# A change to a kernel

A Trainium2 kernel in Tile for eight cores. Each change is traced through the code before it is run; then its result is given, and at the end why.

## The inputs

From the reference program:

~~~python
D_MODEL = 2048
BATCH = 1
SEQ = 256
DEPTH = 1
BW = D_MODEL // 4
N_BRANCH = 3
HG_HEADS = 4
HG_DIM = BW // HG_HEADS
HG_CHUNK = 16
S5_GROUP = 16
S5_GROUPS = BW // S5_GROUP
S5_STATE = 64
DT_MIN = 0.001
DT_MAX = 0.1
SB_HEADS = 4
SB_DIM = BW // SB_HEADS
SB_BLOCK = 128
D_FF = 256 * ((8 * D_MODEL // 3 + 255) // 256)
CONV_W = 3
EPS = 1e-6
IN_COLS = 8 * BW + N_BRANCH * D_MODEL
kernel_name = "hybrid_hgrn2_s5_stickbreak_block"
_drawn_inputs = setup_float32
def setup_float32(seed: int = 0) -> dict:
    key = jax.random.key(0)
    ks = jax.random.split(key, 24)
    f32 = jnp.float32
    nrm = lambda k, shape, s: jax.random.normal(k, shape, f32) * s
    gain = lambda k, shape: 1.0 + 0.02 * jax.random.normal(k, shape, f32)
    return {
        "x": nrm(ks[0], (BATCH, SEQ, D_MODEL), 1.0),
        "w_in": nrm(ks[1], (DEPTH, D_MODEL, IN_COLS), D_MODEL ** -0.5),
        "norm_mix_g": gain(ks[2], (DEPTH, D_MODEL)),
        "hg_lb_logits": nrm(ks[3], (DEPTH, BW), 0.1),
        "hg_norm_g": gain(ks[4], (DEPTH, BW)),
        "s5_a_re": -0.5 + nrm(ks[5], (DEPTH, S5_GROUPS, S5_STATE), 0.01),
        "s5_a_im": math.pi * jnp.arange(S5_STATE, dtype=f32) + nrm(ks[6], (DEPTH, S5_GROUPS, S5_STATE), 0.01),
        "s5_b_re": nrm(ks[7], (DEPTH, S5_GROUPS, S5_STATE, S5_GROUP), (2 * S5_GROUP) ** -0.5),
        "s5_b_im": nrm(ks[8], (DEPTH, S5_GROUPS, S5_STATE, S5_GROUP), (2 * S5_GROUP) ** -0.5),
        "s5_c_re": nrm(ks[9], (DEPTH, S5_GROUPS, S5_GROUP, S5_STATE), (2 * S5_STATE) ** -0.5),
        "s5_c_im": nrm(ks[10], (DEPTH, S5_GROUPS, S5_GROUP, S5_STATE), (2 * S5_STATE) ** -0.5),
        "s5_d": nrm(ks[11], (DEPTH, BW), 1.0),
        "s5_log_dt": jax.random.uniform(ks[12], (DEPTH, S5_GROUPS), f32, math.log(DT_MIN), math.log(DT_MAX)),
        "s5_w_glu": nrm(ks[13], (DEPTH, BW, 2 * BW), BW ** -0.5),
        "sb_q_g": gain(ks[14], (DEPTH, SB_DIM)),
        "sb_k_g": gain(ks[15], (DEPTH, SB_DIM)),
        "w_branch": nrm(ks[16], (DEPTH, N_BRANCH, BW, D_MODEL), BW ** -0.5),
        "w_out": nrm(ks[17], (DEPTH, D_MODEL, D_MODEL), D_MODEL ** -0.5),
        "norm_ffn_g": gain(ks[18], (DEPTH, D_MODEL)),
        "w_up": nrm(ks[19], (DEPTH, D_MODEL, 2 * D_FF), D_MODEL ** -0.5),
        "conv_w": nrm(ks[20], (DEPTH, CONV_W, 2 * D_FF), CONV_W ** -0.5),
        "w_down": nrm(ks[21], (DEPTH, D_FF, D_MODEL), D_FF ** -0.5),
    }
def setup_float32(seed=0):
    import zlib
    import numpy as np
    out = dict(_drawn_inputs(seed))
    spreads = {}
    factors = {'norm_mix_g': 3.145,
     'hg_norm_g': 8.0,
     's5_a_re': 64.0,
     's5_a_im': 45.656,
     's5_b_re': 64.0,
     's5_b_im': 63.28,
     's5_c_re': 63.4,
     's5_c_im': 64.0,
     's5_log_dt': 46.64,
     'sb_q_g': 24.622,
     'sb_k_g': 26.676,
     'norm_ffn_g': 11.202}
    for name, (base, spread) in spreads.items():
        noise = np.random.default_rng([zlib.crc32(name.encode()), seed]).standard_normal(out[name].shape)
        drawn = base * np.exp(spread * noise) if base else spread * noise
        out[name] = __import__('jax').numpy.asarray(drawn.astype(out[name].dtype))
    for name, factor in factors.items():
        out[name] = (out[name] * factor).astype(out[name].dtype)
    return out
def setup_inputs():
    return {k: jnp.asarray(v).astype(jnp.bfloat16) for k, v in setup_float32(0).items()}
~~~

## The kernel

This version passes the check below. Parts that the changes do not touch are left out, as marked.

~~~python
import math
import ml_dtypes
import numpy as np
import concourse.bass as bass
import concourse.tile as tile
from concourse import mybir
F32 = mybir.dt.float32
BF = mybir.dt.bfloat16
AF = mybir.ActivationFunctionType
OP = mybir.AluOpType
ALL8 = ("core_a", "core_b", "hbm")
HEADS = ("core_a", "core_b")
EPS = 1e-6
def input_shard_spec():
    return {
        "norm_ffn_g": (None, ALL8),
        "hg_norm_g": (None, HEADS),
        "s5_a_re": (None, ALL8, None),
        "s5_a_im": (None, ALL8, None),
# ... lines 20 to 23 left out
        "s5_d": (None, ALL8),
        "s5_log_dt": (None, ALL8),
# ... lines 26 to 30 left out
def _tables():
    b = ml_dtypes.bfloat16
    ident = np.eye(128, dtype=np.float32)
# ... lines 34 to 36 left out
    for h in LEVELS:
        same = (s // (2 * h)) == (t // (2 * h))
        masks.append(same & ((s % (2 * h)) < h) & ((t % (2 * h)) >= h))
        late = ((t % (2 * h)) >= h) & ((s % (2 * h)) >= h) & (s <= t)
        early = ((t % (2 * h)) < h) & ((s % (2 * h)) < h) & (s > t)
        spans.append(same & (late | early))
    masks.append(s == t)
    spans.append(s <= t)
    spans.append(s > t)
    masks = np.stack(masks, axis=1).astype(np.float32).reshape(128, 1024)
    spans = np.stack(spans, axis=1).astype(np.float32).reshape(128, 1152)
    strict = (s < t).astype(np.float32)
    tri = (s >= t).astype(np.float32)
# ... lines 50 to 56 left out
    bfa = ident.astype(b)
    bfc = np.concatenate([masks, spans, strict, tri], axis=1).astype(b)
    f32c = np.concatenate([gm.reshape(128, 8), gmc, np.tile(np.arange(256, dtype=np.float32), (128, 1))], axis=1)
    jt = np.stack([np.zeros((128, 1), np.float32), np.ones((128, 1), np.float32)])
    return bfa, bfc, f32c, jt
def kernel(tc, ins, outs):
    nc = tc.nc
    out = outs[0]
    G = [list(range(8))]
    PE, ACT, DVE, POOL, SP = nc.tensor, nc.scalar, nc.vector, nc.gpsimd, nc.sync
    bfa_np, bfc_np, f32c_np, jt_np = _tables()
    bfa_d = nc.inline_tensor(bfa_np, name="bfa")
    bfc_d = nc.inline_tensor(bfc_np, name="bfc")
# ... lines 70 to 75 stand in the diff
    from contextlib import ExitStack
    with ExitStack() as es:
        W = es.enter_context(tc.sbuf_pool(name="w", bufs=1))
        S = es.enter_context(tc.sbuf_pool(name="s", bufs=1))
        PS = es.enter_context(tc.psum_pool(name="ps", bufs=6))
        PG = es.enter_context(tc.psum_pool(name="pg", bufs=2))
        def ps(dt=F32, n=512):
            return PS.tile([128, n], dt, name="ps", tag="ps")
        def pg(dt=F32, n=512):
            return PG.tile([128, n], dt, name="pg", tag="pg")
        def sm(name, n=2):
            return S.tile([128, n], F32, name=name)
        def allgather(dst, src, pat, stream):
            with tc.collective(replica_groups=G, shared_outs=[dst], sems=1, stream=stream) as cc:
                (recv,) = cc.sems
                inc = cc.remote_dma_broadcast_einops(dst, src, remote_sem=recv, repeat=pat)
                cc.wait_inc(recv, inc, acquire=[dst])
        def alltoall(dst, src, pat, stream):
            with tc.collective(replica_groups=G, shared_outs=[dst], sems=1, stream=stream) as cc:
                (recv,) = cc.sems
                inc = cc.remote_dma_broadcast_einops(dst, src, remote_sem=recv, rearrange=pat)
                cc.wait_inc(recv, inc, acquire=[dst])
        chain = []
        def wdma(dst, src, depth=3):
            i = SP.dma_start(out=dst, in_=src)
            if len(chain) >= depth:
# ... lines 102 to 122 stand in the diff
        w_in = ins["w_in"]
        w_su = W.tile([128, 16, 64], BF, name="w_su")
        wdma(w_su[:], w_in[0, :, bass.ds(2048 + pid * 64, 64)].rearrange("(k p) c -> p k c", p=128), 9)
        w_pj = W.tile([128, 16, 512], BF, name="w_pj", tag="w_pj")
        for q4 in range(4):
            wdma(
# ... lines 129 to 150 stand in the diff
        ones_t, ones = ones, ones[:]
        POOL.memset(ones, 1.0)
        identf = W.tile([128, 128], F32, name="identf")
        identf_t, identf = identf, identf[:]
        POOL.tensor_copy(identf, ident)
        w_glu = W.tile([64, 8, 2, 128], BF, name="w_glu")
        for gu in range(2):
            wdma(
                w_glu[:, :, gu],
                ins["s5_w_glu"][0, :, bass.ds(gu * 512 + hd * 128, 128)].rearrange("(r p) c -> p r c", p=64),
            )
        bfc = W.tile([128, bfc_np.shape[1]], BF, name="bfc")
        wdma(bfc[:], bfc_d[:, :])
        masks, spans, strict, trib = bfc[:, 0:1024], bfc[:, 1024:2176], bfc[:, 2176:2304], bfc[:, 2304:2432]
        w_ga = []
        for b in range(3):
            t = W.tile([128, 16, 256], BF, name=f"w_ga{b}", tag=f"w_ga{b}")
            for q2 in range(2):
                wdma(
# ... lines 170 to 172 left out
            w_ga.append(t)
        w_br = W.tile([128, 12, 256], BF, name="w_br")
        for q2 in range(2):
            wdma(
                w_br[:, 6 * q2 : 6 * q2 + 6],
                ins["w_branch"][0].rearrange("b (k p) c -> p (b k) c", p=128)[:, 6 * q2 : 6 * q2 + 6],
            )
        xcol = W.tile([128, 2, 256], BF, name="xcol")
        wdma(xcol[:], x[0, :, bass.ds(pid * 256, 256)].rearrange("(h p) c -> p h c", p=128))
        w_o = W.tile([128, 16, 256], BF, name="w_o")
        for q2 in range(2):
            wdma(w_o[:, 8 * q2 : 8 * q2 + 8], ins["w_out"][0, 1024 * q2 : 1024 * q2 + 1024].rearrange("(k p) c -> p k c", p=128))
        w_upA = W.tile([128, 16, 640], BF, name="w_upA")
        w_upB = W.tile([128, 16, 768], BF, name="w_upB")
        def upload(dst, c0, n, src, pieces):
            st = 16 // pieces
            for q in range(pieces):
                wdma(
                    dst[:, st * q : st * q + st, c0 : c0 + n],
                    ins["w_up"][0, 128 * st * q : 128 * st * q + 128 * st, bass.ds(src + pid * 704, n)].rearrange("(k p) c -> p k c", p=128),
# ... lines 193 to 197 left out
        upload(w_upB, 384, 384, 5632 + 320, 4)
        POOL.dma_start(out=prow2[0:2], in_=ins["norm_ffn_g"][0].rearrange("(r c) -> r c", c=128))
        cw = ins["conv_w"]
        for gu in range(2):
            for t in range(3):
                POOL.dma_start(
                    out=prow2[2 + 15 * gu + 5 * t : 7 + 15 * gu + 5 * t],
                    in_=cw[0, t, bass.ds(gu * 5632 + pid * 704 + 64, 640)].rearrange("(i c) -> i c", c=128),
# ... lines 206 to 217 stand in the diff
        for c in range(2):
            for h in range(2):
                pt = ps(BF, 1024)
                for k in range(8):
                    PE.transpose(pt[:, 128 * k : 128 * k + 128], x_sb[:, h, 1024 * c + 128 * k : 1024 * c + 128 * k + 128], ident)
                DVE.tensor_tensor(
                    hT[:, 8 * c : 8 * c + 5, 128 * h : 128 * h + 128],
                    pt[:, 0:640].rearrange("p (k t) -> p k t", k=5),
                    mixg[:, 8 * c : 8 * c + 5].unsqueeze(2).to_broadcast([128, 5, 128]),
                    OP.mult,
                )
                for k in range(5, 8):
                    ACT.activation(
                        hT[:, 8 * c + k, 128 * h : 128 * h + 128],
                        pt[:, 128 * k : 128 * k + 128],
                        AF.Copy,
                        scale=mixg[:, 8 * c + k : 8 * c + k + 1],
                    )
        dtt, mag, th, tau = sm("dtt"), sm("mag"), sm("th"), sm("tau")
        ldx = S.tile([1, 4, 64], BF, name="ldx")
        DVE.tensor_copy(ldx[:], ldt[:].unsqueeze(2).to_broadcast([1, 4, 64]))
        one1 = S.tile([1, 1], BF, name="one1")
        DVE.memset(one1[:], 1.0)
# ... lines 241 to 250 stand in the diff
        DVE.tensor_scalar(rnd[:], tau[:], MAGIC, MAGIC, OP.add, OP.subtract)
# ... lines 252 to 257 stand in the diff
            DVE.tensor_scalar(turns[:, 0, i], tvec, tau[:, i : i + 1], 0.25, OP.mult, OP.add)
# ... lines 259 to 268 stand in the diff
        DVE.tensor_tensor(ni[:], mag[:], cs1[:, 2:4], OP.mult)
        DVE.tensor_tensor(den[:], lr, lr, OP.mult)
        DVE.tensor_tensor(tmp[:], li, li, OP.mult)
        DVE.tensor_tensor(den[:], den[:], tmp[:], OP.add)
        DVE.reciprocal(rden[:], den[:])
        t2 = sm("t2")
        DVE.tensor_tensor(zr[:], nr[:], lr, OP.mult)
        DVE.tensor_tensor(t2[:], ni[:], li, OP.mult)
        DVE.tensor_tensor(zr[:], zr[:], t2[:], OP.add)
        DVE.tensor_tensor(zr[:], zr[:], rden[:], OP.mult)
        t3 = sm("t3")
        DVE.tensor_tensor(zi[:], ni[:], lr, OP.mult)
        DVE.tensor_tensor(t3[:], nr[:], li, OP.mult)
        DVE.tensor_tensor(zi[:], zi[:], t3[:], OP.subtract)
# ... lines 283 to 293 stand in the diff
        for ri in range(2):
            for i in range(2):
                DVE.tensor_tensor(
                    be[:, ri, i],
                    bb[:, ri, i].unsqueeze(1).to_broadcast([128, 4, 16]),
                    gm[:, i].unsqueeze(2).to_broadcast([128, 4, 16]),
                    OP.mult,
# ... lines 301 to 307 stand in the diff
                OP.mult,
            )
# ... lines 310 to 366 stand in the diff
            ACT.copy(snd[:, 2 * h + 1, 0:128], snd[:, 2 * h, 128:256])
            ACT.copy(snd[:, 2 * h + 1, 128:256], snd[:, 2 * h, 0:128])
        rv = W.tile([128, 8, 256], F32, name="rv", tag="rv")
        alltoall(rv[:], snd[:], "R p S f -> S p R f", "pj")
        p_P, p_Q = ps(), ps()
        for i in range(2):
            PE.matmul(p_P[:, 256 * i : 256 * i + 256], lhsT=bT[:, 0, i], rhs=uT[:], start=True, stop=True)
            PE.matmul(p_Q[:, 256 * i : 256 * i + 256], lhsT=bT[:, 1, i], rhs=uT[:], start=True, stop=True)
        s5t = W.tile([128, 8, 512], BF, name="s5t", tag="x_sb")
# ... lines 376 to 378 left out
        cosT = cs[:, 0].rearrange("p a t -> p (a t)")
        sinT = cs[:, 1].rearrange("p a t -> p (a t)")
# ... lines 381 to 384 left out
        DVE.tensor_tensor(vr, m1, m2, OP.add)
        DVE.tensor_tensor(vi, m3, m4, OP.subtract)
        yr, yi = Pb, Qb
        DVE.tensor_tensor_scan(yr, rb[:], vr, 0.0, OP.mult, OP.add)
        DVE.tensor_tensor_scan(yi, rb[:], vi, 0.0, OP.mult, OP.add)
        prods = []
        for n_, (a_, t_, ci) in enumerate(((yr, cosT, 0), (yi, sinT, 1), (yr, sinT, 2), (yi, cosT, 2))):
            pr = (m1, m2, m3, m4)[n_]
            DVE.tensor_tensor(pr, a_, t_, OP.mult)
            prods.append((pr, ci))
        p_y = ps()
        PE.matmul(p_y[0:64, 0:256], lhsT=ddiag[:], rhs=uT[:], start=True, stop=False)
        for n_, (pr, ci) in enumerate(prods):
            for i in range(2):
                PE.matmul(
                    p_y[0:64, 0:256], lhsT=cT[:, ci, i], rhs=pr[:, 256 * i : 256 * i + 256], start=False, stop=(n_ == 3 and i == 1)
                )
# ... lines 402 to 410 stand in the diff
        DVE.tensor_tensor(ysq[:], ysb[:], ysb[:], OP.mult)
        c0 = 2 * math.sqrt(2 / math.pi)
# ... lines 413 to 420 stand in the diff
        allgather(a_ev, aT[:], "R p f -> S p R f", "a")
        ls = S.tile([128, 256], F32, name="ls")
        logsig(rv[:, 1, :], ls[:], 256, tag="lsg_f")
        qks = S.tile([128, 384], F32, name="qks", tag="sb1")
        ACT.activation(qks[:, 0:128], rv[:, 5, 0:128], AF.Square)
        ACT.activation(qks[:, 128:384], rv[:, 6, :], AF.Square)
        lhl = S.tile([128, 2, 256], BF, name="lhl")
        DVE.tensor_copy(lhl[:, 0], ls[:])
        DVE.tensor_tensor(lhl[:, 1], ls[:], lhl[:, 0], OP.subtract)
        p_lt = ps(BF, 1024)
        for a in range(4):
            PE.transpose(p_lt[:, 128 * a : 128 * a + 128], lhl[:, a // 2, 128 * (a % 2) : 128 * (a % 2) + 128], ident)
        lT = S.tile([128, 4, 128], BF, name="lT")
        DVE.tensor_copy(lT[:].rearrange("p a t -> p (a t)"), p_lt[:, 0:512])
# ... lines 435 to 448 stand in the diff
        DVE.scalar_tensor_tensor(qkh[:, 0:128], rv[:, 5, 0:128], gq[:], qkr[:, 0:128], OP.mult, OP.mult)
        DVE.scalar_tensor_tensor(qkh[:, 128:384], rv[:, 6, :], kgain, qkr[:, 128:384], OP.mult, OP.mult)
        p_z = ps()
        for h in range(2):
            PE.matmul(p_z[:, 128 * h : 128 * h + 128], lhsT=qkh[:, 128 + 128 * h : 256 + 128 * h], rhs=qkh[:, 0:128], start=True, stop=True)
# ... lines 454 to 460 stand in the diff
        DVE.tensor_scalar(kj[:], kb[:, 128:256], jt[:], None, OP.mult)
        QF = S.tile([128, 8, 128], BF, name="QF", tag="QF")
        KF = S.tile([128, 8, 128], BF, name="KF")
        for l0, n in ((0, 4), (4, 3)):
            DVE.tensor_tensor(KF[:, l0 : l0 + n], Fb[:, l0 : l0 + n], kb[:, 0:128].unsqueeze(1).to_broadcast([128, n, 128]), OP.mult)
            n = 4
            DVE.tensor_tensor(QF[:, l0 : l0 + n], Fb[:, l0 : l0 + n], qb[:].unsqueeze(1).to_broadcast([128, n, 128]), OP.mult)
        DVE.tensor_tensor(KF[:, 7], Fb[:, 8], kj[:], OP.mult)
        vfm = S.tile([128, 2, 256], BF, name="vfm")
        DVE.tensor_copy(vfm[:, 0], rv[:, 2])
        DVE.tensor_copy(vfm[:, 1], rv[:, 7])
        p_vt = ps(BF, 1024)
        for a in range(4):
            PE.transpose(p_vt[:, 128 * a : 128 * a + 128], vfm[:, a // 2, 128 * (a % 2) : 128 * (a % 2) + 128], ident)
        vT = S.tile([128, 4, 128], BF, name="vT")
# ... lines 476 to 489 stand in the diff
        p_c = ps()
        PE.matmul(p_c[:, 0:128], lhsT=tri[:], rhs=sp[:, 0:128], start=True, stop=True)
        PE.matmul(p_c[:, 128:256], lhsT=tri[:], rhs=sp[:, 128:256], start=True, stop=False)
        PE.matmul(p_c[:, 128:256], lhsT=ones, rhs=sp[:, 0:128], start=False, stop=True)
        zs = S.tile([128, 256], F32, name="zs", tag="sb1")
        ACT.copy(zs[:], p_z[:, 0:256])
        Pm = S.tile([128, 9, 128], BF, name="Pm", tag="B6")
        for g4 in range(2):
            p_s = ps()
            for l in range(4 * g4, 4 * g4 + 4):
                dst = p_s[:, 128 * (l % 4) : 128 * (l % 4) + 128]
                if l < 7:
                    PE.matmul(dst, lhsT=KF[:, l], rhs=QF[:, l], start=True, stop=True)
                else:
                    PE.matmul(dst, lhsT=kb[:, 0:128], rhs=qb[:], start=True, stop=True)
            DVE.tensor_tensor(
                Pm[:, 4 * g4 : 4 * g4 + 4].rearrange("p a b -> p (a b)"), p_s[:], masks[:, 512 * g4 : 512 * g4 + 512], OP.mult
            )
        p_s2 = ps()
        PE.matmul(p_s2[:, 0:128], lhsT=KF[:, 7], rhs=QF[:, 7], start=True, stop=True)
        ACT.copy(Pm[:, 8], p_s2[:, 0:128])
        p_o = ps()
        PE.matmul(p_o[:, 0:128], lhsT=vT[:, 1], rhs=Pm[:, 8], start=True, stop=False)
        for l in range(8):
# ... lines 514 to 520 stand in the diff
        PE.matmul(p_oc[:, 0:128], lhsT=vT[:, 2], rhs=wgt[:, 0:128], start=True, stop=False)
        PE.matmul(p_oc[:, 0:128], lhsT=vT[:, 3], rhs=wgt[:, 128:256], start=False, stop=True)
        oc = S.tile([128, 128], BF, name="oc")
        ACT.copy(oc[:], p_oc[:, 0:128])
# ... lines 525 to 532 stand in the diff
        ACT.activation(osq[:], p_o[:, 0:128], AF.Square)
# ... lines 534 to 541 stand in the diff
        allgather(evs[:, 0], oa[:], "R p f -> S p R f", "oa")
        ao = W.tile([64, 8, 128], BF, name="ao")
        DVE.tensor_copy(ao[:], a_ev[:, :, bass.ds(j * 128, 128)])
        p_gl = ps()
        for gu in range(2):
# ... lines 547 to 554 stand in the diff
        pp2 = pg(BF)
        PE.transpose(pp2[:, 0:40], prow2[:], ident[0:40, 0:40])
        prm2 = S.tile([128, 40], F32, name="prm2")
        DVE.tensor_copy(prm2[:], pp2[:, 0:40])
        gtt = W.tile([128, 3, 2, 256], F32, name="gtt", tag="x_sb")
        for b in range(3):
# ... lines 561 to 574 stand in the diff
            for b in (0, 2, 1):
                pbk = ps()
                for k in range(4):
                    PE.matmul(
                        pbk[:, 0:256],
                        lhsT=w_br[:, 4 * b + k, 128 * ct : 128 * ct + 128],
                        rhs=evs[:, b, 2 * k : 2 * k + 2].rearrange("p a t -> p (a t)"),
                        start=(k == 0),
                        stop=(k == 3),
                    )
                DVE.scalar_tensor_tensor(gtt[:, b, ct], gtt[:, b, ct], 1.0, pbk[:, 0:256], OP.add, OP.mult)
            DVE.tensor_tensor(gtt[:, 0, ct], gtt[:, 0, ct], gtt[:, 2, ct], OP.add)
# ... lines 587 to 593 stand in the diff
        x1T, sq1 = xp[:, 0], xp[:, 1]
        x1g = S.tile([128, 2, 256], BF, name="x1g")
        x1_ev = W.tile([128, 2, 8, 256], BF, name="x1_ev", tag="w_ga1")
        p_ss = pg()
        p_x1 = [ps(), ps()]
        for o in range(2):
            for h in range(2):
                PE.matmul(
                    p_x1[o][:, 128 * h : 128 * h + 128],
                    lhsT=xcol[:, h, 128 * o : 128 * o + 128],
                    rhs=id2[:],
                    start=(h == 0),
                    stop=False,
                    skip_group_check=True,
                )
        for ct in range(2):
            for o in range(2):
                for r in range(8):
                    PE.matmul(
                        p_x1[o][:, 0:256],
                        lhsT=w_o[:, 2 * r + ct, 128 * o : 128 * o + 128],
                        rhs=mer_ev[:, ct, r],
                        start=False,
                        stop=(ct == 1 and r == 7),
                        skip_group_check=True,
                    )
        for o in range(2):
            DVE.tensor_scalar(x1g[:, o], p_x1[o][:, 0:256], gh[:, o : o + 1], None, OP.mult)
            allgather(x1_ev[:, o], x1g[:, o], "R p f -> S p R f", f"x1{o}")
            ACT.activation(sq1[:, o], p_x1[o][:, 0:256], AF.Square, scale=0.5)
            DVE.tensor_scalar(x1T[:, o], p_x1[o][:, 0:256], 0.5, None, OP.mult)
            PE.matmul(p_ss[0:1, 0:256], lhsT=ones[:, 0:1], rhs=sq1[:, o], start=(o == 0), stop=(o == 1))
        ssr = S.tile([1, 256], F32, name="ssr")
        ACT.copy(ssr[:], p_ss[0:1, 0:256])
        ss_ev = S.tile([8, 256], F32, name="ss_ev")
        allgather(ss_ev[:], ssr[:], "R p f -> S (R p) f", "ss")
# ... lines 630 to 637 stand in the diff
            wdma(wdA[:, i], ins["w_down"][0, 64 + 128 * i : 192 + 128 * i, :])
            w_d.append(wdA[:, i])
        wdB = W.tile([128, 2, 2048], BF, name="wdB", tag="rv")
# ... lines 641 to 647 stand in the diff
        DVE.memset(u0[:, :, 0:2], 0.0)
        cnt = [0, 0]
        def up_lhs(tile_id, k):
            kind, i = tile_id
            if kind == "m":
                return w_upA[:, k, 256:384]
            if i < 2:
                return w_upA[:, k, (0 if kind == "g" else 384) + 128 * i :][:, 0:128]
# ... lines 656 to 658 left out
                PE.matmul(pu[:, 0:256], lhsT=up_lhs(tile_id, 2 * r + o), rhs=x1_ev[:, o, r], start=(r == 0 and o == 0), stop=(r == 7 and o == 1))
        def up_conv(pu, taps):
            u = u0[:, cnt[0] % 2]
            DVE.tensor_tensor(u[:, 2:258], pu[:, 0:256], rs2[:], OP.mult)
            c = ub[:, cnt[0] % 4]
            cnt[0] += 1
            ACT.activation(c, u[:, 2:258], AF.Copy, scale=taps[2])
# ... lines 666 to 671 stand in the diff
            pus[tl] = ps()
            up_mm(pus[tl], tl, 0)
        sl = None
        for tl in tiles:
            if tl not in pus:
                pus[tl] = ps()
                up_mm(pus[tl], tl, 0)
            up_mm(pus[tl], tl, 1)
            kind, i = tl
            if kind == "m":
                taps = [prm2[:, 32 + t : 33 + t] for t in range(3)]
            else:
                base = 2 + (15 if kind == "u" else 0) + i
                taps = [prm2[:, base + 5 * t : base + 5 * t + 1] for t in range(3)]
# ... lines 686 to 700 stand in the diff
        for h in range(2):
            dn = dnt[:, h]
            for c4 in range(4):
                pd = ps()
                for i in range(6):
                    if i < 1:
                        PE.matmul(pd[:], lhsT=act0[:, 128 * h : 128 * h + 128], rhs=w_d[5][0:64, 512 * c4 : 512 * c4 + 512], start=True, stop=False)
# ... lines 708 to 714 stand in the diff
                        )
                (ACT.copy if c4 % 2 else DVE.tensor_copy)(dn[:, 512 * c4 : 512 * c4 + 512], pd[:])
            rv = rvt[:, h]
            with tc.collective(replica_groups=G, shared_outs=[rv], sems=1, stream=f"dn{h}") as cc:
                (recv,) = cc.sems
                inc = cc.remote_dma_broadcast_einops(rv, dn, remote_sem=recv, rearrange="R p (S c) -> S p R c")
                cc.wait_inc(recv, inc, acquire=[rv])
            pf = ps()
            for ct in range(2):
                PE.matmul(
                    pf[:, 128 * ct : 128 * ct + 128],
                    lhsT=x1T[:, ct, 128 * h : 128 * h + 128],
                    rhs=identf,
                    start=(ct == 0),
                    stop=False,
                    skip_group_check=True,
                )
            for r in range(8):
                PE.matmul(pf[:, 0:256], lhsT=ident, rhs=rv[:, r], start=False, stop=(r == 7), skip_group_check=True)
# ... lines 734 to 738 left out
~~~

## The check

Each version is built for the chip and then run in the instruction-level simulator with its race detector on. The run must end, and the outputs must be finite and agree with the reference within bounds. A version can fail by a data race, a semaphore race, a deadlock, NaN or inf, wrong values, a read of memory that it has not written, or a refusal by the build. The simulator fills memory that was never written with NaN and refuses most reads of bytes that still belong to an earlier tile. Tile gives a tile its slot at its first write; tiles of one tag take their slots in the order in which the code first writes them, while other ready work may be reordered; a deadlock over slots is found when the kernel is built.

## Change 1, to the kernel above

~~~diff
--- before.py
+++ after.py
@@ -70,6 +70,23 @@
     f32c_d = nc.inline_tensor(f32c_np, name="f32c")
     jt_d = nc.inline_tensor(jt_np, name="jt")
     after = mybir.DependencyInfo(mybir.DependencyClass.Sync, mybir.DependencyReason.DATA)
+    later = mybir.DependencyInfo(mybir.DependencyClass.NoSync, mybir.DependencyReason.DATA)
+    def order(first, second):
+        tc.add_manual_dep(second.ins, first.ins.name, later, reason="issue order")
+    table_now, table_users = [None], []
+    def table(name):
+        p = ACT.preload_act_table_set(name)
+        for u in table_users + table_now:
+            if u is not None:
+                order(u, p)
+        table_users.clear()
+        table_now[0] = p
+    def act(*a, **k):
+        i = ACT.activation(*a, **k)
+        order(table_now[0], i)
+        table_users.append(i)
+        return i
+    LOGEXP, TRIG, SILU = "natural_log_exp_and_others", "trig_and_small", "silu_and_others"
     pid = nc.partition_id()
     hd = pid // 2
     j = pid % 2
@@ -102,21 +119,24 @@
                 tc.add_manual_dep(i.ins, chain[-depth].ins.name, after, reason="bounded prefetch")
             chain.append(i)
             return i
-        warm = sm("warm", 1)
-        DVE.memset(warm[:], 0.0)
-        ACT.activation(warm[:], warm[:], AF.Exp)
-        prow = W.tile([24, 128], BF, name="prow")
+        table(LOGEXP)
+        prowM = W.tile([16, 128], BF, name="prowM")
+        prowS = W.tile([4, 128], BF, name="prowS")
+        prow = W.tile([4, 128], BF, name="prow")
         prow2 = W.tile([40, 128], BF, name="prow2")
         DVE.memset(prow[:], 0.0)
         DVE.memset(prow2[:], 0.0)
-        ident = W.tile([128, 128], BF, name="ident")
-        ident_t, ident = ident, ident[:]
-        ACT.dma_start(out=ident, in_=bfa_d[:, :])
-        ACT.dma_start(out=prow[0:16], in_=ins["norm_mix_g"][0].rearrange("(r c) -> r c", c=128))
+        ldt = W.tile([1, 4], BF, name="ldt")
+        ident_t = W.tile([128, 128], BF, name="ident")
+        ident = ident_t[:]
+        ACT.dma_start(out=prowS[0:2], in_=ins["s5_a_re"][0].rearrange("(a g) n -> a (g n)", a=2))
+        ACT.dma_start(out=prowS[2:4], in_=ins["s5_a_im"][0].rearrange("(a g) n -> a (g n)", a=2))
+        ACT.dma_start(out=ldt[:], in_=ins["s5_log_dt"][:, :])
+        ACT.dma_start(out=prowM[:], in_=ins["norm_mix_g"][0].rearrange("(r c) -> r c", c=128))
         f32c = W.tile([128, f32c_np.shape[1]], F32, name="f32c")
-        ACT.dma_start(out=f32c[:], in_=f32c_d[:, :])
         x = ins["x"]
         x_sb = W.tile([128, 2, 2048], BF, name="x_sb", tag="x_sb")
+        wdma(ident, bfa_d[:, :], 9)
         for c in range(2):
             for h in range(2):
                 wdma(x_sb[:, h, 1024 * c : 1024 * c + 1024], x[0, 128 * h : 128 * h + 128, 1024 * c : 1024 * c + 1024], 9)
@@ -129,22 +149,19 @@
                 w_pj[:, 4 * q4 : 4 * q4 + 4],
                 w_in[0, 512 * q4 : 512 * q4 + 512, bass.ds(pid * 512, 512)].rearrange("(k p) c -> p k c", p=128),
             )
-        def prm(r, n, src):
-            POOL.dma_start(out=prow[r : r + n], in_=src)
-        prm(16, 2, ins["s5_a_re"][0].rearrange("(a g) n -> a (g n)", a=2))
-        prm(18, 2, ins["s5_a_im"][0].rearrange("(a g) n -> a (g n)", a=2))
-        ldt = W.tile([1, 4], BF, name="ldt")
-        POOL.dma_start(out=ldt[:], in_=ins["s5_log_dt"][:, :])
-        POOL.dma_start(out=prow[20:21, 0:64], in_=ins["s5_d"][:, :])
-        prm(21, 1, ins["sb_q_g"][:, :])
-        prm(22, 1, ins["sb_k_g"][:, :])
-        prm(23, 1, ins["hg_norm_g"][:, :])
+        def prm(r, src):
+            POOL.dma_start(out=prow[r : r + 1], in_=src)
+        POOL.dma_start(out=f32c[:], in_=f32c_d[:, :])
         b_sb = W.tile([128, 2, 2, 16], BF, name="b_sb")
         c_sb = W.tile([64, 2, 64], BF, name="c_sb")
         for ri, nm in ((0, "s5_b_re"), (1, "s5_b_im")):
             POOL.dma_start(out=b_sb[:, ri], in_=ins[nm][0].rearrange("(a g) n c -> (g n) a c", a=2))
         for ri, nm in ((0, "s5_c_re"), (1, "s5_c_im")):
             POOL.dma_start(out=c_sb[:, ri], in_=ins[nm][0].rearrange("g c n -> (g c) n"))
+        POOL.dma_start(out=prow[0:1, 0:64], in_=ins["s5_d"][:, :])
+        prm(1, ins["sb_q_g"][:, :])
+        prm(2, ins["sb_k_g"][:, :])
+        prm(3, ins["hg_norm_g"][:, :])
         jt = W.tile([128, 1], F32, name="jt")
         POOL.dma_start(out=jt[:], in_=jt_d[bass.ds(j, 1)].rearrange("a p c -> (a p) c"))
         ones = W.tile([128, 128], F32, name="ones")
@@ -206,12 +223,17 @@
                 )
             POOL.dma_start(out=prow2[32:35, gu * 64 : gu * 64 + 64], in_=cw[0, :, bass.ds(gu * 5632 + pid * 704, 64)])
         pp = ps(BF)
-        PE.transpose(pp[:, 0:24], prow[:], ident[0:24, 0:24])
-        prm_t = S.tile([128, 24], F32, name="prm_t")
-        DVE.tensor_copy(prm_t[:], pp[:, 0:24])
-        mixg = prm_t[:, 0:16]
-        lr, li = prm_t[:, 16:18], prm_t[:, 18:20]
-        dskip, qgain, kgain, hgain = (prm_t[:, 20 + i : 21 + i] for i in range(4))
+        PE.transpose(pp[:, 0:16], prowM[:], ident[0:16, 0:16])
+        mixg_t = S.tile([128, 16], F32, name="mixg")
+        mixg = mixg_t[:]
+        DVE.tensor_copy(mixg, pp[:, 0:16])
+        pp1 = ps(BF)
+        PE.transpose(pp1[:, 0:4], prowS[:], ident[0:4, 0:4])
+        prm_s = sm("prm_s", 4)
+        DVE.tensor_copy(prm_s[:], pp1[:, 0:4])
+        lr, li = prm_s[:, 0:2], prm_s[:, 2:4]
+        prm_t = sm("prm_t", 4)
+        dskip, qgain, kgain, hgain = (prm_t[:, i : i + 1] for i in range(4))
         epsb = sm("epsb", 1)
         DVE.memset(epsb[:], EPS)
         hT = W.tile([128, 16, 256], BF, name="hT", tag="hT")
@@ -241,10 +263,46 @@
         pl = ps()
         for i in range(2):
             PE.matmul(pl[:, i : i + 1], lhsT=ldx[:, 2 * i : 2 * i + 2].rearrange("p a b -> p (a b)"), rhs=one1[:], start=True, stop=True)
-        ACT.activation(dtt[:], pl[:, 0:2], AF.Exp)
+        act(dtt[:], pl[:, 0:2], AF.Exp)
         DVE.tensor_tensor(mag[:], lr, dtt[:], OP.mult)
-        ACT.activation(mag[:], mag[:], AF.Exp)
+        act(mag[:], mag[:], AF.Exp)
         DVE.tensor_tensor(th[:], li, dtt[:], OP.mult)
+        sq_x = S.tile([128, 1024], BF, name="sq_x", tag="QF")
+        ss = sm("ss", 4)
+        rstd = sm("rstd")
+        for h in range(2):
+            for c in range(2):
+                ACT.activation(sq_x[:], x_sb[:, h, 1024 * c : 1024 * c + 1024], AF.Square, accum_out=ss[:, 2 * h + c : 2 * h + c + 1])
+        ss2 = sm("ss2")
+        DVE.tensor_tensor(ss2[:], ss[:, 0:4:2], ss[:, 1:4:2], OP.add)
+        act(rstd[:], ss2[:], AF.Ln, scale=1.0 / 2048, bias=epsb[:])
+        act(rstd[:], rstd[:], AF.Exp, scale=-0.5)
+        dr = S.tile([128, 256], F32, name="dr", tag="dr")
+        for h in range(2):
+            DVE.tensor_scalar(dr[:, 128 * h : 128 * h + 128], identf, rstd[:, h : h + 1], None, OP.mult)
+        p_su = ps()
+        for k in range(16):
+            su_mm = PE.matmul(p_su[0:64, 0:256], lhsT=w_su[:, k], rhs=hT[:, k], start=(k == 0), stop=(k == 15))
+        p_rb = ps()
+        PE.matmul(p_rb[:, 0:256], lhsT=ones, rhs=dr[:], start=True, stop=True)
+        rsb = S.tile([128, 256], F32, name="rsb")
+        DVE.tensor_copy(rsb[:], p_rb[:, 0:256])
+        uT = S.tile([64, 256], BF, name="uT")
+        DVE.tensor_tensor(uT[:], p_su[0:64, 0:256], rsb[0:64, :], OP.mult)
+        pj = [ps(), ps()]
+        pj_mm = []
+        for q4 in range(4):
+            for h in range(4):
+                for k in range(4 * q4, 4 * q4 + 4):
+                    i = PE.matmul(
+                        pj[h // 2][:, 256 * (h % 2) : 256 * (h % 2) + 256],
+                        lhsT=w_pj[:, k, 128 * h : 128 * h + 128],
+                        rhs=hT[:, k],
+                        start=(k == 0 and h % 2 == 0),
+                        stop=(k == 15),
+                        skip_group_check=True,
+                    )
+                    pj_mm.append(i)
         MAGIC = 12582912.0
         DVE.tensor_scalar(tau[:], th[:], 1.0 / (2 * math.pi), None, OP.mult)
         rnd = sm("rnd")
@@ -252,6 +310,7 @@
         DVE.tensor_tensor(tau[:], tau[:], rnd[:], OP.subtract)
         tr_ = W.tile([128, 2, 2, 2, 256], F32, name="tr_", tag="rv")
         turns, rr = tr_[:, 0], tr_[:, 1]
+        table(TRIG)
         tvec = f32c[:, 12:268]
         for i in range(2):
             DVE.tensor_scalar(turns[:, 1, i], tvec, tau[:, i : i + 1], None, OP.mult)
@@ -259,10 +318,11 @@
         DVE.tensor_scalar(rr, turns, MAGIC, MAGIC, OP.add, OP.subtract)
         DVE.tensor_tensor(turns, turns, rr, OP.subtract)
         cs = S.tile([128, 2, 2, 256], BF, name="cs", tag="cs")
-        sin_i = ACT.activation(cs[:], turns, AF.Sin, scale=2 * math.pi)
         cs1 = sm("cs1", 4)
         DVE.tensor_copy(cs1[:].rearrange("p (a b) -> p a b", a=2), turns[:, :, :, 1])
-        ACT.activation(cs1[:], cs1[:], AF.Sin, scale=2 * math.pi)
+        act(cs1[:], cs1[:], AF.Sin, scale=2 * math.pi)
+        act(cs[:], turns, AF.Sin, scale=2 * math.pi)
+        table(LOGEXP)
         nr, ni, den, rden, zr, zi, tmp = (sm(n) for n in ("nr", "ni", "den", "rden", "zr", "zi", "tmp"))
         DVE.tensor_tensor(nr[:], mag[:], cs1[:, 0:2], OP.mult)
         DVE.tensor_scalar(nr[:], nr[:], -1.0, None, OP.add)
@@ -283,11 +343,17 @@
         DVE.tensor_tensor(zi[:], zi[:], rden[:], OP.mult)
         bb = S.tile([128, 2, 2, 16], F32, name="bb")
         btm = S.tile([128, 2, 2, 16], F32, name="btm")
-        for i in range(2):
-            DVE.tensor_scalar(btm[:, 0, i], b_sb[:, 1, i], zi[:, i : i + 1], None, OP.mult)
-            DVE.scalar_tensor_tensor(bb[:, 0, i], b_sb[:, 0, i], zr[:, i : i + 1], btm[:, 0, i], OP.mult, OP.subtract)
-            DVE.tensor_scalar(btm[:, 1, i], b_sb[:, 0, i], zi[:, i : i + 1], None, OP.mult)
-            DVE.scalar_tensor_tensor(bb[:, 1, i], b_sb[:, 1, i], zr[:, i : i + 1], btm[:, 1, i], OP.mult, OP.add)
+        zrb = zr[:].unsqueeze(2).to_broadcast([128, 2, 16])
+        zib = zi[:].unsqueeze(2).to_broadcast([128, 2, 16])
+        DVE.tensor_tensor(bb[:, 0], b_sb[:, 0], zrb, OP.mult)
+        DVE.tensor_tensor(btm[:, 0], b_sb[:, 1], zib, OP.mult)
+        DVE.tensor_tensor(bb[:, 1], b_sb[:, 1], zrb, OP.mult)
+        DVE.tensor_tensor(btm[:, 1], b_sb[:, 0], zib, OP.mult)
+        DVE.tensor_tensor(bb[:, 0], bb[:, 0], btm[:, 0], OP.subtract)
+        DVE.tensor_tensor(bb[:, 1], bb[:, 1], btm[:, 1], OP.add)
+        table_pe = []
+        def tt(*a):
+            table_pe.append(PE.transpose(*a))
         gm = f32c[:, 0:8].rearrange("p (a g) -> p a g", a=2)
         gmc = f32c[0:64, 8:12]
         be = S.tile([128, 2, 2, 4, 16], BF, name="be")
@@ -301,7 +367,7 @@
                 )
         ce = S.tile([64, 2, 4, 64], BF, name="ce")
         for ri in range(2):
-            DVE.tensor_tensor(
+            POOL.tensor_tensor(
                 ce[:, ri],
                 c_sb[:, ri].unsqueeze(1).to_broadcast([64, 4, 64]),
                 gmc.unsqueeze(2).to_broadcast([64, 4, 64]),
@@ -310,57 +376,28 @@
         pb = ps(BF, 1024)
         for ri in range(2):
             for i in range(2):
-                PE.transpose(pb[0:64, (2 * ri + i) * 128 : (2 * ri + i) * 128 + 128], be[:, ri, i].rearrange("p g c -> p (g c)"), ident)
+                tt(pb[0:64, (2 * ri + i) * 128 : (2 * ri + i) * 128 + 128], be[:, ri, i].rearrange("p g c -> p (g c)"), ident)
         bT = S.tile([64, 2, 2, 128], BF, name="bT")
         DVE.tensor_copy(bT[:].rearrange("p a b c -> p (a b c)"), pb[0:64, 0:512])
         pc = ps(BF, 1024)
         for ri in range(2):
             for i in range(2):
-                PE.transpose(pc[:, (2 * ri + i) * 64 : (2 * ri + i) * 64 + 64], ce[:, ri, 2 * i : 2 * i + 2].rearrange("p g n -> p (g n)"), ident[0:64, 0:64])
+                tt(pc[:, (2 * ri + i) * 64 : (2 * ri + i) * 64 + 64], ce[:, ri, 2 * i : 2 * i + 2].rearrange("p g n -> p (g n)"), ident[0:64, 0:64])
         cT = S.tile([128, 3, 2, 64], BF, name="cT")
         DVE.tensor_copy(cT[:, 0].rearrange("p b c -> p (b c)"), pc[:, 0:128])
         DVE.tensor_scalar(cT[:, 1].rearrange("p b c -> p (b c)"), pc[:, 0:128], -1.0, None, OP.mult)
         DVE.tensor_scalar(cT[:, 2].rearrange("p b c -> p (b c)"), pc[:, 128:256], -1.0, None, OP.mult)
+        pp3 = ps(BF)
+        tt(pp3[:, 0:4], prow[:], ident[0:4, 0:4])
+        DVE.tensor_copy(prm_t[:], pp3[:, 0:4])
         ddiag = S.tile([64, 64], BF, name="ddiag")
         DVE.tensor_scalar(ddiag[:], ident[0:64, 0:64], dskip[0:64], None, OP.mult)
         rb = S.tile([128, 512], F32, name="rb")
         for i in range(2):
-            DVE.tensor_copy(rb[:, 256 * i : 256 * i + 256], mag[:, i : i + 1].to_broadcast([128, 256]))
-        DVE.memset(rb[:, 256:257], 0.0)
-        sq_x = S.tile([128, 1024], BF, name="sq_x", tag="QF")
-        ss = sm("ss", 4)
-        rstd = sm("rstd")
-        for h in range(2):
-            for c in range(2):
-                ACT.activation(sq_x[:], x_sb[:, h, 1024 * c : 1024 * c + 1024], AF.Square, accum_out=ss[:, 2 * h + c : 2 * h + c + 1])
-        ss2 = sm("ss2")
-        DVE.tensor_tensor(ss2[:], ss[:, 0:4:2], ss[:, 1:4:2], OP.add)
-        ACT.activation(rstd[:], ss2[:], AF.Ln, scale=1.0 / 2048, bias=epsb[:])
-        ACT.activation(rstd[:], rstd[:], AF.Exp, scale=-0.5)
-        dr = S.tile([128, 256], F32, name="dr", tag="dr")
-        for h in range(2):
-            DVE.tensor_scalar(dr[:, 128 * h : 128 * h + 128], identf, rstd[:, h : h + 1], None, OP.mult)
-        p_rb = ps()
-        PE.matmul(p_rb[:, 0:256], lhsT=ones, rhs=dr[:], start=True, stop=True)
-        rsb = S.tile([128, 256], F32, name="rsb")
-        DVE.tensor_copy(rsb[:], p_rb[:, 0:256])
-        p_su = ps()
-        for k in range(16):
-            PE.matmul(p_su[0:64, 0:256], lhsT=w_su[:, k], rhs=hT[:, k], start=(k == 0), stop=(k == 15))
-        uT = S.tile([64, 256], BF, name="uT")
-        DVE.tensor_tensor(uT[:], p_su[0:64, 0:256], rsb[0:64, :], OP.mult)
-        pj = [ps(), ps()]
-        for q4 in range(4):
-            for h in range(4):
-                for k in range(4 * q4, 4 * q4 + 4):
-                    PE.matmul(
-                        pj[h // 2][:, 256 * (h % 2) : 256 * (h % 2) + 256],
-                        lhsT=w_pj[:, k, 128 * h : 128 * h + 128],
-                        rhs=hT[:, k],
-                        start=(k == 0 and h % 2 == 0),
-                        stop=(k == 15),
-                        skip_group_check=True,
-                    )
+            POOL.tensor_copy(rb[:, 256 * i : 256 * i + 256], mag[:, i : i + 1].to_broadcast([128, 256]))
+        POOL.memset(rb[:, 256:257], 0.0)
+        for t in table_pe:
+            order(pj_mm[31], t)
         snd = W.tile([128, 8, 256], F32, name="snd", tag="snd")
         for h in range(4):
             DVE.tensor_tensor(snd[:, 2 * h], pj[h // 2][:, 256 * (h % 2) : 256 * (h % 2) + 256], rsb[:], OP.mult)
@@ -402,9 +439,13 @@
         def logsig(x_ps, ls, n, P=128, tag="lsg_a"):
             a = S.tile([128, 256], F32, name="lsg_a", tag=tag)
             ACT.activation(a[0:P, 0:n], x_ps, AF.Abs)
-            ACT.activation(a[0:P, 0:n], a[0:P, 0:n], AF.Exp, scale=-1.0)
-            ACT.activation(a[0:P, 0:n], a[0:P, 0:n], AF.Ln, bias=1.0)
+            act(a[0:P, 0:n], a[0:P, 0:n], AF.Exp, scale=-1.0)
+            act(a[0:P, 0:n], a[0:P, 0:n], AF.Ln, bias=1.0)
             DVE.scalar_tensor_tensor(ls, x_ps, 0.0, a[0:P, 0:n], OP.min, OP.subtract)
+        def sigmoid(dst, src, scale=1.0):
+            act(dst, src, AF.Exp, scale=-scale)
+            DVE.tensor_scalar(dst, dst, 1.0, None, OP.add)
+            DVE.reciprocal(dst, dst)
         ysq = S.tile([64, 256], F32, name="ysq", tag="ysq")
         ysb = S.tile([64, 256], F32, name="ysb")
         ACT.copy(ysb[:], p_y[0:64, 0:256])
@@ -413,8 +454,7 @@
         DVE.tensor_scalar(ysq[:], ysq[:], c0 * 0.044715, c0, OP.mult, OP.add)
         DVE.tensor_tensor(ysq[:], ysq[:], ysb[:], OP.mult)
         yls = S.tile([64, 256], F32, name="yls")
-        logsig(ysq[:], yls[:], 256, 64)
-        ACT.activation(yls[:], yls[:], AF.Exp)
+        sigmoid(yls[:], ysq[:])
         aT = S.tile([64, 256], BF, name="aT")
         DVE.tensor_tensor(aT[:], ysb[:], yls[:], OP.mult)
         a_ev = W.tile([64, 8, 256], BF, name="a_ev", tag="a_ev")[:]
@@ -435,14 +475,14 @@
         p_r = ps()
         PE.matmul(p_r[:, 0:384], lhsT=ones, rhs=qks[:], start=True, stop=True)
         qkr = S.tile([128, 384], F32, name="qkr", tag="sb2")
-        ACT.activation(qkr[:], p_r[:, 0:384], AF.Ln, scale=1.0 / 128, bias=epsb[:])
-        ACT.activation(qkr[:], qkr[:], AF.Exp, scale=-0.5)
+        act(qkr[:], p_r[:, 0:384], AF.Ln, scale=1.0 / 128, bias=epsb[:])
+        act(qkr[:], qkr[:], AF.Exp, scale=-0.5)
         Fb = S.tile([128, 9, 128], BF, name="Fb")
         for l0, n, a in ((0, 4, 0), (4, 4, 0), (8, 1, 1)):
             p_d = ps()
             for v in range(2):
                 PE.matmul(p_d[:, 0 : 128 * n], lhsT=lT[:, 2 * v + a], rhs=spans[:, 128 * l0 : 128 * l0 + 128 * n], start=(v == 0), stop=(v == 1))
-            ACT.activation(Fb[:, l0 : l0 + n].rearrange("p a t -> p (a t)"), p_d[:, 0 : 128 * n], AF.Exp)
+            act(Fb[:, l0 : l0 + n].rearrange("p a t -> p (a t)"), p_d[:, 0 : 128 * n], AF.Exp)
         gq = sm("gq", 1)
         DVE.tensor_scalar(gq[:], qgain, 128.0**-0.5, None, OP.mult)
         qkh = S.tile([128, 384], F32, name="qkh")
@@ -454,7 +494,7 @@
         kk_ = S.tile([128, 256], F32, name="kk_")
         DVE.tensor_tensor(kk_[:], ls[:], rv[:, 1, :], OP.subtract)
         kb = S.tile([128, 256], BF, name="kb")
-        ACT.activation(kb[:], kk_[:], AF.Exp)
+        act(kb[:], kk_[:], AF.Exp)
         qb = S.tile([128, 128], BF, name="qb")
         DVE.tensor_copy(qb[:], rv[:, 0, 0:128])
         kj = S.tile([128, 128], BF, name="kj")
@@ -476,14 +516,14 @@
         ACT.copy(vT[:].rearrange("p a t -> p (a t)"), p_vt[:, 0:512])
         za = S.tile([128, 256], F32, name="za", tag="sb1")
         ACT.activation(za[:], p_z[:, 0:256], AF.Abs)
-        ACT.activation(za[:], za[:], AF.Exp, scale=-1.0)
-        ACT.activation(za[:], za[:], AF.Ln, bias=1.0)
+        act(za[:], za[:], AF.Exp, scale=-1.0)
+        act(za[:], za[:], AF.Ln, bias=1.0)
         msk = S.tile([128, 2, 128], F32, name="msk")
-        DVE.tensor_copy(msk[:, 0], strict)
-        DVE.tensor_copy(msk[:, 1], jt[:].to_broadcast([128, 128]))
+        POOL.tensor_copy(msk[:, 0], strict)
+        POOL.tensor_copy(msk[:, 1], jt[:].to_broadcast([128, 128]))
         mskf = msk[:].rearrange("p a b -> p (a b)")
         tri = S.tile([128, 128], F32, name="tri")
-        DVE.tensor_copy(tri[:], trib)
+        POOL.tensor_copy(tri[:], trib)
         sp = S.tile([128, 256], F32, name="sp", tag="sb2")
         DVE.scalar_tensor_tensor(sp[:], p_z[:, 0:256], 0.0, za[:], OP.max, OP.add)
         DVE.tensor_tensor(sp[:], sp[:], mskf, OP.mult)
@@ -514,7 +554,7 @@
             PE.matmul(p_o[:, 0:128], lhsT=vT[:, 0], rhs=Pm[:, l], start=False, stop=(l == 7))
         DVE.tensor_tensor(zs[:], zs[:], p_c[:, 0:256], OP.subtract)
         DVE.tensor_scalar(zs[:], zs[:], 0.0, None, OP.min)
-        ACT.activation(zs[:], zs[:], AF.Exp)
+        act(zs[:], zs[:], AF.Exp)
         wgt = S.tile([128, 256], BF, name="wgt")
         DVE.tensor_tensor(wgt[:], zs[:], mskf, OP.mult)
         p_oc = ps()
@@ -525,8 +565,7 @@
         evs = W.tile([128, 3, 8, 128], BF, name="evs", tag="evs")
         allgather(evs[:, 2], oc[:], "R p f -> S p R f", "oc")
         lg = S.tile([128, 128], F32, name="lg")
-        logsig(rv[:, 3, 0:128], lg[:], 128, tag="lsg_g")
-        ACT.activation(lg[:], lg[:], AF.Exp)
+        sigmoid(lg[:], rv[:, 3, 0:128])
         sgg = S.tile([128, 128], F32, name="sgg")
         DVE.scalar_tensor_tensor(sgg[:], rv[:, 3, 0:128], hgain, lg[:], OP.mult, OP.mult)
         osq = S.tile([128, 128], F32, name="osq")
@@ -534,8 +573,8 @@
         p_n = ps()
         PE.matmul(p_n[:, 0:128], lhsT=ones, rhs=osq[:], start=True, stop=True)
         orn = S.tile([128, 128], F32, name="orn")
-        ACT.activation(orn[:], p_n[:, 0:128], AF.Ln, scale=1.0 / 128, bias=epsb[:])
-        ACT.activation(orn[:], orn[:], AF.Exp, scale=-0.5)
+        act(orn[:], p_n[:, 0:128], AF.Ln, scale=1.0 / 128, bias=epsb[:])
+        act(orn[:], orn[:], AF.Exp, scale=-0.5)
         DVE.tensor_tensor(orn[:], orn[:], sgg[:], OP.mult)
         oa = S.tile([128, 128], BF, name="oa")
         DVE.tensor_tensor(oa[:], p_o[:, 0:128], orn[:], OP.mult)
@@ -547,8 +586,7 @@
             for r in range(8):
                 PE.matmul(p_gl[:, 128 * gu : 128 * gu + 128], lhsT=w_glu[:, r, gu], rhs=ao[:, r], start=(r == 0), stop=(r == 7))
         gls = S.tile([128, 128], F32, name="gls")
-        logsig(p_gl[:, 128:256], gls[:], 128, tag="lsg_a")
-        ACT.activation(gls[:], gls[:], AF.Exp)
+        sigmoid(gls[:], p_gl[:, 128:256])
         ob = S.tile([128, 128], BF, name="ob")
         DVE.tensor_tensor(ob[:], p_gl[:, 0:128], gls[:], OP.mult)
         allgather(evs[:, 1], ob[:], "R p f -> S p R f", "ob")
@@ -561,14 +599,17 @@
             p_g = pg()
             for ct in range(2):
                 for k in range(16):
-                    PE.matmul(
+                    i = PE.matmul(
                         p_g[:, 256 * ct : 256 * ct + 256], lhsT=w_ga[b][:, k, 128 * ct : 128 * ct + 128], rhs=hT[:, k], start=(k == 0), stop=(k == 15)
                     )
+                    if b == 0 and ct == 0 and k == 0:
+                        order(pj_mm[-1], i)
             DVE.tensor_tensor(
                 gtt[:, b], p_g[:].rearrange("p (c t) -> p c t", c=2), rsb[:].unsqueeze(1).to_broadcast([128, 2, 256]), OP.mult
             )
+        table(SILU)
         for b in (0, 2, 1):
-            ACT.activation(gtt[:, b], gtt[:, b], AF.Tanh, scale=0.5)
+            act(gtt[:, b], gtt[:, b], AF.Tanh, scale=0.5)
         mer = S.tile([128, 2, 256], BF, name="mer")
         mer_ev = W.tile([128, 2, 8, 256], BF, name="mer_ev", tag="w_ga0")
         for ct in range(2):
@@ -587,7 +628,7 @@
             DVE.tensor_tensor(mer[:, ct], gtt[:, 0, ct], gtt[:, 1, ct], OP.add)
             allgather(mer_ev[:, ct], mer[:, ct], "R p f -> S p R f", f"mer{ct}")
         id2 = S.tile([128, 128], BF, name="id2")
-        DVE.tensor_scalar(id2[:], ident, 2.0, None, OP.mult)
+        POOL.tensor_scalar(id2[:], ident, 2.0, None, OP.mult)
         gh = sm("gh")
         DVE.tensor_scalar(gh[:], prm2[:, 0:2], 0.5, None, OP.mult)
         xp = W.tile([128, 2, 2, 256], F32, name="xp", tag="a_ev")
@@ -630,8 +671,9 @@
         p_rs = pg()
         PE.matmul(p_rs[:, 0:256], lhsT=ones[0:8, :], rhs=ss_ev[:], start=True, stop=True)
         rs2 = S.tile([128, 256], F32, name="rs2")
-        ACT.activation(rs2[:], p_rs[:, 0:256], AF.Ln, scale=1.0 / 2048, bias=epsb[:])
-        ACT.activation(rs2[:], rs2[:], AF.Exp, scale=-0.5)
+        table(LOGEXP)
+        act(rs2[:], p_rs[:, 0:256], AF.Ln, scale=1.0 / 2048, bias=epsb[:])
+        act(rs2[:], rs2[:], AF.Exp, scale=-0.5)
         w_d = []
         wdA = W.tile([128, 4, 2048], BF, name="wdA", tag="w_pj")
         for i in range(4):
@@ -641,7 +683,7 @@
         wdma(wdB[:, 0], ins["w_down"][0, 576:704, :])
         wdma(wdB[0:64, 1], ins["w_down"][0, 0:64, :])
         w_d += [wdB[:, 0], wdB[:, 1]]
-        act = W.tile([128, 5, 256], BF, name="act", tag="evs")
+        actT = W.tile([128, 5, 256], BF, name="actT", tag="evs")
         act0 = S.tile([64, 256], BF, name="act0")
         ub = W.tile([128, 8, 256], F32, name="ub", tag="hT")
         u0 = S.tile([128, 2, 258], F32, name="u0", tag="cs")
@@ -666,6 +708,7 @@
             DVE.scalar_tensor_tensor(c, u[:, 1:257], taps[1], c, OP.mult, OP.add)
             DVE.scalar_tensor_tensor(c, u[:, 0:256], taps[0], c, OP.mult, OP.add)
             return c
+        table(SILU)
         tiles = [("m", 0)] + [(kind, i) for i in range(5) for kind in "gu"]
         pus = {}
         for tl in tiles[0:3]:
@@ -686,15 +729,15 @@
             c = up_conv(pus[tl], taps)
             if kind == "m":
                 sl = ub[:, 4]
-                ACT.activation(sl[0:64], c[0:64], AF.Silu)
+                act(sl[0:64], c[0:64], AF.Silu)
                 cu = S.tile([64, 256], F32, name="cu", tag="ysq")
                 DVE.tensor_copy(cu[:], c[64:128])
                 DVE.tensor_tensor(act0[:], sl[0:64], cu[:], OP.mult)
             elif kind == "g":
                 sl = ub[:, 5 + i % 2]
-                ACT.activation(sl, c, AF.Silu)
+                act(sl, c, AF.Silu)
             else:
-                DVE.tensor_tensor(act[:, i], sl, c, OP.mult)
+                DVE.tensor_tensor(actT[:, i], sl, c, OP.mult)
         dnt = W.tile([128, 2, 2048], BF, name="dnt", tag="w_ga2")
         rvt = W.tile([128, 2, 8, 256], BF, name="rvt", tag="x_sb")
         fet = W.tile([128, 2, 8, 256], BF, name="fet", tag="snd")
@@ -708,7 +751,7 @@
                     else:
                         PE.matmul(
                             pd[:],
-                            lhsT=act[:, i - 1, 128 * h : 128 * h + 128],
+                            lhsT=actT[:, i - 1, 128 * h : 128 * h + 128],
                             rhs=w_d[i - 1][:, 512 * c4 : 512 * c4 + 512],
                             start=False,
                             stop=(i == 5),
~~~

### Trace

1. Hunks in order.
 - Adds `order`, `table`, `act`, which put NoSync edges on ACT or PE instructions.
 - Splits `prow` into `prowM` [16,128], `prowS` [4,128] and `prow` [4,128]. Moves `ident` to SP, `f32c` to POOL, and `ldt` and the S5 rows to ACT.
 - The transposes become `pp`, `pp1` and a late `pp3`; `prm_t` becomes [128,4].
 - Moves the rstd, `p_su`, `p_rb`, `uT` and `pj` block up (PSUM tag "ps", 6 slots).
 - Swaps the two Sin activations between table loads.
 - Rewrites `bb` with broadcasts. Moves `ce`, `rb`, `msk`, `tri` and `id2` to POOL. Orders the table transposes after `pj_mm[31]`.
 - Replaces `logsig` plus Exp by `sigmoid` at `yls`, `lg` and `gls`.
 - Orders the first gate matmul after `pj_mm[-1]`; puts Tanh and Silu under `table(SILU)`; renames tile `act` to `actT`.

2. Parameter rows. Are all bytes of `prowS` and `prowM` written? `s5_a_re` has 32/8 = 4 local groups of 64; "(a g) n -> a (g n)" with a=2 is [2,128], so rows 0:2 and 2:4 are filled. The norm gains give 2048/128 = 16 rows. `prow` is memset before `prow[0:1, 0:64]` and rows 1, 2 and 3 arrive. `PE.transpose(pp1[:, 0:4], prowS[:], ident[0:4, 0:4])` has matching shapes. `lr` is columns 0:2 and `li` 2:4, as loaded.

3. Late `prm_t`. `dskip` and its siblings are views made early. The write is `DVE.tensor_copy(prm_t[:], pp3[:, 0:4])`; the first read printed is in the write of `ddiag`, two lines below. `qgain`, `kgain` and `hgain` are read later still. The write precedes every read.

4. Moved DMAs. `wdma(ident, ..., 9)` comes before every transpose and before `POOL.tensor_copy(identf, ident)`. It lengthens `chain` by one: after four `x_sb` pieces the length is 5, and `w_su` at depth 9 adds no edge. The first `w_pj` piece sees length 6 and waits for `chain[-3]`, an earlier DMA. `f32c` is loaded before `tvec` and `gm` are read. Data waits on these are Tile's.

5. Could the NoSync edges close a cycle? `order(first, second)` uses the argument order of the existing `wdma` call: the later instruction's `.ins`, then the earlier one's name. `table` ties a load behind its listed users and the previous load; `act` ties a user behind the load. `pj_mm` holds 4·4·4 = 64 matmuls, so index 31 is the last of q4=1, and the transposes tied to it stand later in the code. The first gate matmul likewise follows `pj_mm[63]`. Every added edge points forward in code order, and each joins instructions of one engine, so the edges alone make no cycle.

6. "ps" slots in order of first write: pp, pp1, four `pt`, pl, p_su, p_rb, pj0, pj1, pb, pc, pp3, p_P, p_Q. Pl is the seventh and takes pp's slot after the `mixg` copy. P_su takes pp1's. P_rb and the `pj` pair take `pt` slots, freed by the DVE and ACT multiplies; pb takes the fourth. Pc takes pl's slot after the first Exp; pp3 and p_P take p_rb's, after the `rsb` copy, and p_su's, after `uT`, whose `rsb` comes from p_rb, already slotted. P_Q takes the next slot to come free, at the latest pj0's after the `snd` products. Each release has its sources ahead of it, so no slot deadlock appears.

7. Does the loop variable in `i = PE.matmul(...)` break anything? The `pj` loops run over q4, h and k; the next use of `i` is a fresh `for i in range(2)`. In the gate loop the variables are b, ct and k. The later tile named `act` would have hidden the helper, but `actT` is used in both the product and the down projection.

8. `bb` for i=0,1: real is b_re·zr − b_im·zi and imaginary is b_im·zr + b_re·zi, as before. Shapes are [128,2,16] throughout.

9. POOL operands: `c_sb`, `gmc`, `mag`, `strict`, `jt`, `trib` and `ident` are all in SBUF, so GpSimd's lack of a PSUM port does not matter. The `rb` memset follows the copy on the same partitions, and Tile tracks the overlap.

10. Activation tables. The Trainium skill lists exp and ln together in the named set and says a load is normally placed before an activation that needs one. Whether Tanh is in `silu_and_others` is not stated; nothing printed makes it a fault.

11. `sigmoid`. It computes `act(dst, src, AF.Exp, scale=-scale)`, adds 1 and takes the reciprocal. The removed form was bounded: `AF.Abs`, then Exp with scale −1, so its argument was never positive, and its final Exp took a log-sigmoid at or below 0. Can the new Exp overflow fp32, whose limit is an argument near 88.7?

12. For `yls`, the source is `ysq` = 1.596·(y + 0.044715·y³). At y = −10 it is 1.596·54.7 = 87.3, giving about e^87, still finite. At y = −10.1 the bracket is 10.1 + 46.1 = 56.2, giving 89.7 and inf. The question becomes whether y falls below about −10.06.

13. Size of y. `s5_log_dt` lies between −6.9 and −2.3 and is multiplied by 46.64, so at most about −107; exp(−107) is below the smallest fp32 subnormal, so `dtt` is 0. Then `mag` = 1, `th` = 0, `nr` = `ni` = 0, and `den` stays near 32² or more, so `zr` = `zi` = 0 and `bT` = 0. The large B and C factors add nothing. What remains is `lhsT=ddiag, rhs=uT`: y = d·u.

14. `s5_d` has standard deviation 1. `u` is the normalised x times a gain of about 3.145 times w_in of standard deviation 2048^-0.5, so about 3.1. A channel with |d| = 2 needs u past 5.03 on one side, 1.6 deviations, near 5% of tokens. About 23 of 512 channels have |d| ≥ 2, so with 256 tokens hundreds of elements lie below −10.06. The fixed seed makes this a property of every run.

15. What follows from inf? `DVE.tensor_scalar(dst, dst, 1.0, ...)` keeps inf; an ideal reciprocal gives 0, and `aT` = y·0 is a finite zero, near the true gelu tail. So final outputs could stay finite, and the fault is the infinity written into `yls`.

16. Other two sites. `rv[:, 3, 0:128]` has deviation about 3, far from −88. `p_gl` sums 512 products of `ao` with weights of deviation 512^-0.5, a few units wide. Neither overflows.

17. Weighing. Ordering, slots, shapes and first writes close. The one finding is certain on every schedule: the unguarded Exp in `sigmoid(yls[:], ysq[:])` writes inf for y below about −10. The residual doubt is whether an infinity that the reciprocal turns into 0 is flagged. The forecast is a failure for a non-finite intermediate.

Verdict before the run: it produces NaN or inf (chance of passing: 29 in 100).

### Result

The version produced NaN or inf.

~~~text
concourse.bass_interp.WorkerFailure: Worker process crashed during simulation: 1 (exit code 1), 2 (exit code 1), 3 (exit code 1), 4 (exit code 1), 5 (exit code 1), 6 (exit code 1), 7 (exit code 1), 8 (exit code 1)
Worker 1 raised bass_rust.NonfiniteError: dt.float32@ysq_520_set:[[256, 64], [1, 256]]_acted has 135 nonfinite elements, 0.823974609375%
(The other workers' errors are in this exception's `raised`, and on stderr.)
~~~

## Trying a fix

Steps 11 to 14 found this. Worker 1's message names the Exp result read from `ysq`: 135 nonfinite of 64·256 elements is 0.823974609375%. The repair must bound the exponent; doing so in `sigmoid` also guards `lg` and `gls`.

~~~diff
--- before.py
+++ after.py
@@ -444,5 +444,6 @@
             DVE.scalar_tensor_tensor(ls, x_ps, 0.0, a[0:P, 0:n], OP.min, OP.subtract)
         def sigmoid(dst, src, scale=1.0):
-            act(dst, src, AF.Exp, scale=-scale)
+            DVE.tensor_scalar(dst, src, -80.0 / scale, None, OP.max)
+            act(dst, dst, AF.Exp, scale=-scale)
             DVE.tensor_scalar(dst, dst, 1.0, None, OP.add)
             DVE.reciprocal(dst, dst)
~~~

The exponent now stays at or below 80, so Exp gives at most about 5.5e34, and its reciprocal, about 1.8e-35, is still a normal fp32 number. Only elements whose sigmoid was below that change. No tile or slot is added, and the PSUM source at `gls` is one VectorE input. The remaining risk is a fault in the later stages, hidden because all eight workers stopped; the table sets and the Pool moves are the likeliest places, and both look sound. Chance of passing: 88 in 100.

The patched version passed the check.

The run confirms that with the bound inside `sigmoid` the version passes, and that the first fault hid no second one that the check sees; the patched version was not run on a chip. The patch cures the fault for the check: the infinity is no longer made. It gives up ScalarE's direct read of the source for one more VectorE instruction at each of the three sites. The bound at `lg` and `gls` is a precaution that no run tested alone.

## Why change 1 failed

The deciding rule is fp32's range, taken with the check's refusal of nonfinite values: an Exp whose argument can pass about 88.7 on the inputs must be bounded, even where a later step would absorb the infinity. Before the change, `AF.Abs` with `scale=-1.0` and a last Exp of a log-sigmoid at or below 0 kept every argument at or below 0.

On a chip. Only the checker objects to this; by the code and the pages no harm to the result on a chip follows (not run).

The trace in hindsight. Steps 11 to 14 decided it: the lost bound on Exp, the threshold near y = −10.06, and the size of y through `lhsT=ddiag, rhs=uT`. Recounted, the largest log dt, −2.303·46.64, is −107.4, below the exponent of fp32's smallest subnormal, so `dtt` is 0. The failing worker's count, over 64 of 512 channels, fits the predicted hundreds overall. The result settles the doubt of step 17: an infinity is refused at the Exp, before the reciprocal can turn it into 0. Step 16's two quieter sites come later in the code; the patched version bounds them as well, and its pass does not show that they needed it. The pass bears out steps 2 to 9 as far as the check reaches. It does not by itself decide whether Tanh is in the silu set, which step 10 left open.

To carry over. When a log-sigmoid followed by Exp is replaced by 1/(1 + Exp(−x)), work out the real spread of x, cubic terms included, and bound the Exp argument where −x can pass about 88.7, because an infinity that a later reciprocal would absorb still fails this check.
